# A change to a kernel

A Trainium2 kernel in raw Bass. Each change is traced through the code before it is run; then its result is given, and at the end why.

## The inputs

From the reference program:

~~~python
D_MODEL = 1024
BATCH = 1
SEQ = 512
DEPTH = 1
DEC_BATCH = 1
DEC_SEQ = 512
PAST_LEN = 128
GRID_W = 64
N_MIXERS = 3
EPS = 1e-6
NA_HEADS = 16
NA_HEAD_DIM = D_MODEL // NA_HEADS
NA_MAX_KH = 8
NA_KW = 16
POOL_WINDOWS = (2, 4, 8, 16)
POOL_GROUPS = 4
POOL_GROUP_DIM = D_MODEL // POOL_GROUPS
GLA_HEADS = 4
GLA_DK = D_MODEL // 2
GLA_DV = D_MODEL
GLA_HEAD_K = GLA_DK // GLA_HEADS
GLA_HEAD_V = GLA_DV // GLA_HEADS
GLA_GATE_RANK = 16
GLA_GATE_TAU = 16.0
GLA_CHUNK = 64
GLA_IN_WIDTH = 2 * GLA_DK + 2 * GLA_DV + 2 * GLA_GATE_RANK
N_EXPERTS = 16
EC_CAPACITY = 2
D_EXPERT = 2048
kernel_name = 'hybrid_bidir_encoder_na_pool_gla_ec'
_drawn_inputs = setup_inputs
def setup_inputs(seed: int = 0) -> dict:
    key = jax.random.key(seed)
    ks = jax.random.split(key, 24)
    n_a, n_b, n_c = _mixer_counts()
    nrm = jax.random.normal
    f32 = jnp.float32
    return {
        'x_prompt': nrm(ks[0], (BATCH, SEQ, D_MODEL), f32),
        'x_sample': nrm(ks[1], (DEC_BATCH, DEC_SEQ, D_MODEL), f32),
        'norm_mix_g': 1.0 + 0.02 * nrm(ks[2], (DEPTH, D_MODEL), f32),
        'norm_ffn_g': 1.0 + 0.02 * nrm(ks[3], (DEPTH, D_MODEL), f32),
        'final_norm_g': 1.0 + 0.02 * nrm(ks[4], (D_MODEL,), f32),
        'na_w_qkv': nrm(ks[5], (n_a, D_MODEL, 3 * D_MODEL), f32) * D_MODEL ** -0.5,
        'na_rpb': 0.02 * nrm(ks[6], (n_a, NA_HEADS, 2 * NA_MAX_KH - 1, 2 * NA_KW - 1), f32),
        'na_w_o': nrm(ks[7], (n_a, D_MODEL, D_MODEL), f32) * D_MODEL ** -0.5,
        'pool_w': nrm(ks[8], (n_b, POOL_GROUPS, POOL_GROUP_DIM, POOL_GROUP_DIM), f32) * POOL_GROUP_DIM ** -0.5,
        'pool_scale': 1.0 + 0.02 * nrm(ks[9], (n_b, D_MODEL), f32),
        'gla_w_in': nrm(ks[10], (n_c, D_MODEL, GLA_IN_WIDTH), f32) * D_MODEL ** -0.5,
        'gla_w_gate_f': nrm(ks[11], (n_c, GLA_GATE_RANK, GLA_DK), f32) * GLA_GATE_RANK ** -0.5,
        'gla_b_gate_f': 0.1 * nrm(ks[12], (n_c, GLA_DK), f32),
        'gla_w_gate_b': nrm(ks[13], (n_c, GLA_GATE_RANK, GLA_DK), f32) * GLA_GATE_RANK ** -0.5,
        'gla_b_gate_b': 0.1 * nrm(ks[14], (n_c, GLA_DK), f32),
        'gla_norm_g': 1.0 + 0.02 * nrm(ks[15], (n_c, GLA_DV), f32),
        'gla_w_o': nrm(ks[16], (n_c, GLA_DV, D_MODEL), f32) * GLA_DV ** -0.5,
        'router_w': nrm(ks[17], (DEPTH, D_MODEL, N_EXPERTS), f32) * D_MODEL ** -0.5,
        'moe_w_gate': nrm(ks[18], (DEPTH, N_EXPERTS, D_MODEL, D_EXPERT), f32) * D_MODEL ** -0.5,
        'moe_w_up': nrm(ks[19], (DEPTH, N_EXPERTS, D_MODEL, D_EXPERT), f32) * D_MODEL ** -0.5,
        'moe_w_down': nrm(ks[20], (DEPTH, N_EXPERTS, D_EXPERT, D_MODEL), f32) * D_EXPERT ** -0.5,
    }
def setup_inputs(seed=0):
    import zlib
    import numpy as np
    out = dict(_drawn_inputs(seed))
    spreads = {}
    factors = {'norm_mix_g': 5.91, 'norm_ffn_g': 3.479, 'final_norm_g': 2.87, 'na_rpb': 7.863}
    for name, (base, spread) in spreads.items():
        noise = np.random.default_rng([zlib.crc32(name.encode()), seed]).standard_normal(out[name].shape)
        drawn = base * np.exp(spread * noise) if base else spread * noise
        out[name] = __import__('jax').numpy.asarray(drawn.astype(out[name].dtype))
    for name, factor in factors.items():
        out[name] = (out[name] * factor).astype(out[name].dtype)
    return out
~~~

## The kernel

This version passes the check below. Parts that the changes do not touch are left out, as marked.

~~~python
import numpy as np
import concourse.bass as bass
from concourse import mybir
from contextlib import ExitStack
F32 = mybir.dt.float32
F32R = mybir.dt.float32r
U32 = mybir.dt.uint32
ALU = mybir.AluOpType
ACT = mybir.ActivationFunctionType
AX = mybir.AxisListType
P = 128
D = 1024
T = 512
TRUNKS = 2
GRID_W = 64
ROWS = T // GRID_W
KW = 16
KH = 8
HEADS = 16
HD = D // HEADS
E = 16
CAP = 2 * T // E
F = 2048
EPS = 1e-6
MASKED = -1e30
KC = D // P
TILES = T // P
QCOLS = GRID_W // TILES
WIN = 2 * P
WIN_COL = [min(max(QCOLS * i - KW // 2, 0), GRID_W - WIN // ROWS) for i in range(TILES)]
KIND = [0, 1, 1, 2]
PAIRED = 2
HALF_TILES = TILES // 2
GROUP = 4
GROUPS = HEADS // GROUP
GC = GROUP * HD
RAW_SLOTS = 8
SLOTS = 4
PAIR = 2048
HALF = F // 2
BANK = 512
LINE = 512
FRONT_Q = TRUNKS * GROUPS
GU_PAIRS = 8
# ... lines 45 to 55 left out
SLOT = {"pre": dict(q=0, k=1), "first": dict(v=2, q=3, k=0), "inner": dict(v=1, w=2, q=3, k=0), "last": dict(v=1, w=2, o=3)}
FRONT_PAIRS = TRUNKS * len(PAIRS)
ROUTER_BANKS = (2, 6)
NORM_BANKS = (2, 3, 6, 7)
FIRST_BANKS = (5, 2, 3, 6, 7, 4, 0, 1)
# ... lines 61 to 66 stand in the diff
    if g is None:
        return at
    return at + pre + {"first": 0, "inner": first + (g - 1) * inner, "last": first + (GROUPS - 2) * inner}[stage_name(g)]
def turn(b, g, job):
    jobs = STAGES["pre" if g is None else stage_name(g)]
    at = [n for n, _ in jobs].index(job)
    bank = jobs[at][1]
# ... lines 74 to 78 left out
HT_AFTER = 6
QUARTER = 32
# ... lines 81 to 86 stand in the diff
    wqkv_v = w_qkv.rearrange("(k p) n -> p k n", p=P)
    wo_v = w_o.rearrange("(k p) n -> p k n", p=P)
    with ExitStack() as ctx:
        def sb(name, shape, dt=F32):
            return ctx.enter_context(nc.sbuf_tensor(name, shape, dt))
        def sem(name):
            return ctx.enter_context(nc.semaphore(name))
        ident = sb("ident", [P, P])
        rw = sb("rw", [P, KC, QUARTER])
        adder = sb("adder", [P, E])
        aff = sb("aff", [P, TILES, 2, TRUNKS * E])
# ... lines 98 to 110 left out
        topv = sb("topv", [LISTS, CAP])
        topi = sb("topi", [LISTS, CAP], U32)
        topt_all = sb("topt", [P, 3, CAP], U32)
        gv_all = sb("gv", [P, 2, CAP])
        gi = sb("gi", [LISTS, 2, CAP])
        topt, gv = topt_all[0:LISTS, :, :], gv_all[0:LISTS, :, :]
        pick = topt_all[:, :, 0:TRUNKS * E].bitcast(F32)
        lows = topt_all[:, 0:2, TRUNKS * E:CAP].bitcast(F32)
# ... lines 119 to 124 stand in the diff
            ut_high = front.enter_context(nc.sbuf_tensor("ut_high", [P, KC * T], F32R, align_bytes=LINE))
            ut_rest = front.enter_context(nc.sbuf_tensor("ut_rest", [P, KC * T], F32R, align_bytes=LINE))
        xt_high, xt_rest = sb_line("xt_high", [P, D], F32R), sb_line("xt_rest", [P, D], F32R)
# ... lines 128 to 134 left out
        early = sb_line("early", [P, TILES * D])
        v = sb_line("v", [P, TILES, GC])
        grow = sb_line("grow", [P, D])
        with ExitStack() as attention:
            v_off = attention.enter_context(nc.sbuf_tensor("v_off", [P, TILES - 1, GC], F32, align_bytes=LINE))
            bias_sb = attention.enter_context(nc.sbuf_tensor("bias_sb", [P, 2, 3, WIN], F32, align_bytes=LINE))
            ot_high = attention.enter_context(nc.sbuf_tensor("ot_high", [P, 2, T], F32R, align_bytes=LINE))
            ot_rest = attention.enter_context(nc.sbuf_tensor("ot_rest", [P, 2, T], F32R, align_bytes=LINE))
# ... lines 143 to 145 left out
        kt = early[:, 2 * T:4 * T].rearrange("p (m t) -> p m t", m=2)
        bias_of = (bias_sb, early[:, 4 * T:4 * T + PAIRED * 3 * WIN].rearrange("p (a c k) -> p a c k", a=PAIRED, c=3))
        scores = [arena[:, r, :].rearrange("p (i k) -> p i k", i=TILES) for r in (3, 0)]
# ... lines 149 to 155 stand in the diff
        silu = xh[:, 1, :]
# ... lines 157 to 161 left out
        ps = ctx.enter_context(nc.psum_tensor("ps", [P, 8 * BANK], F32))
        def bank(b, n=1):
            return ps[:, b * BANK:(b + n) * BANK]
# ... lines 165 to 172 left out
        raw_in = [sem(f"raw_in{j}") for j in range(RAW_SLOTS)]
        voff_in = sem("voff_in")
        h_out = sem("h_out")
        u_out = sem("u_out")
        gathered = sem("gathered")
# ... lines 178 to 182 left out
        high_done = sem("high_done")
        rest_done = sem("rest_done")
        pair_used = sem("pair_used")
# ... lines 186 to 195 left out
        scaled = sem("scaled")
# ... lines 197 to 201 left out
        max_done = sem("max_done")
# ... lines 203 to 216 left out
        lg_step = sem("lg_step")
        lexp_done = sem("lexp_done")
        aff_done = sem("aff_done")
        afft_mm = sem("afft_mm")
        top_step = sem("top_step")
# ... lines 222 to 228 stand in the diff
        last_in = sem("last_in")
# ... lines 230 to 248 left out
        def wait_copied(eng, b, g, job):
            bank, before = turn(b, g, job)
            eng.wait_ge(free[bank], before + 1)
# ... lines 252 to 254 left out
        def head_count(b, g):
            return HEADS * b + GROUP * g
        @block.sync
        def _(sp):
# ... lines 259 to 262 left out
            def gate_up_rows(e, h, jj):
                rows_ = (w_gate, w_up)[jj % 2][bass.ds(e * D + (jj // 2) * 2 * P, 2 * P), h * HALF:(h + 1) * HALF]
                return rows_.rearrange("(k p) n -> p k n", p=P)
            def down_rows(e, h, jj):
                return w_down[bass.ds(e * F + h * HALF + jj * 2 * P, 2 * P), :].rearrange("(k p) n -> p k n", p=P)
            def load_pair(e, i, src):
                sp.wait_ge(rest_done, SLOTS * (body_q(e, i) - RAW_SLOTS // SLOTS) + i % SLOTS + 1)
                r = i % RAW_SLOTS
                sp.dma_start(raws[r].rearrange("p (k n) -> p k n", k=src.shape[1]), src).then_inc(raw_in[r], 16)
            def load_first(i):
                if i < SLOTS:
                    return load(FRONT_Q, i, gate_up_rows(0, 0, i))
                if i < SLOTS + 2:
                    sp.wait_ge(voff_in, 32 * TRUNKS * GROUPS)
                elif i == SLOTS + 2:
# ... lines 278 to 283 stand in the diff
                if n >= FRONT_PAIRS:
                    return load_first(n - FRONT_PAIRS)
                what, g = PAIRS[n % len(PAIRS)]
                if what == "w":
                    src = wo_v[:, 2 * g:2 * g + 2, :]
                else:
                    c = "qkv".index(what) * D + g * GC
                    src = wqkv_v[:, :, c:c + GC]
# ... lines 292 to 317 left out
            for b in range(TRUNKS):
# ... lines 319 to 333 left out
                load_bias(b, GROUPS, 1)
# ... lines 335 to 346 stand in the diff
                for n in (2 * c, 2 * c + 1):
                    i = 2 * (n % 2)
                    sp.dma_start(h_rows[c][:, i:i + 2, :], h_dram[2 * n * P:2 * (n + 1) * P, :].rearrange("(i p) d -> p i d", p=P)).then_inc(h_in[n], 16)
                for jj in (2 * c, 2 * c + 1):
                    load_pair(E - 1, GU_PAIRS + D_PAIRS + jj, down_rows(E - 1, 1, jj))
            for t in range(FIN_TILES):
                sp.wait_ge(fin_done, t + 1)
# ... lines 354 to 357 left out
        def _(pool):
# ... lines 359 to 365 left out
            for b in range(TRUNKS):
                if b:
                    pool.wait_ge(u_out, 32 * b)
                    pool.wait_ge(h_out, 16 * b)
                    pool.dma_start(*rows_of(xh, x, b)).then_inc(xh_in, 16)
                if b + 1 < TRUNKS:
                    pool.wait_ge(s_mm, HEADS * (b + 1))
                    for i in range(TILES):
# ... lines 374 to 379 stand in the diff
                pool.dma_start(src, out).then_inc(h_out, 16)
                pool.wait_ge(grow_in, 16)
                for i in range(TILES):
                    pool.wait_ge(scaled, TILES * b + i + 1)
                    nc.gpsimd.tensor_tensor(arena[:, i, :], arena[:, i, :], grow[:, :], ALU.mult).then_inc(xs_done, 1)
                    if i % 2:
                        pool.wait_ge(xs_done, TILES * b + i + 1)
                        out, src = rows_of(arena, u_dram, b, i - 1, i + 1)
# ... lines 388 to 399 stand in the diff
                    gather(e + 1)
                if e:
                    pool.wait_ge(scattered, 16 * e)
                    pool.sem_inc(ys_free, 1)
                pool.wait_ge(ys_done, e + 2)
                pool.indirect_dma_start(h_dram, bass.IndirectOffsetOnAxis(ap=rows[:, e:e + 1], axis=0), ys, None,
                                        compute_op=ALU.add).then_inc(scattered, 16)
# ... lines 407 to 413 left out
        def _(act):
            def high(q, j):
                act.wait_ge(raw_in[j], 16 * (q + 1))
                nc.scalar.copy(w_high[:, j, :], raw[:, j, :]).then_inc(high_done, 1)
# ... lines 418 to 422 left out
            def root(c):
                act.wait_ge(var_done, c + 2)
                cols = slice(TILES * c, TILES * (c + 1) if c < 3 * TRUNKS else TILES * c + 1)
# ... lines 426 to 448 left out
            def next_high(b, g, what, last_job, q):
                wait_full(act, b, g, last_job)
                high(q, SLOT["pre" if g is None else stage_name(g)][what])
# ... lines 452 to 478 left out
            def scale_h(b):
                act.wait_ge(rstd_done, b + 1)
                act.wait_ge(rt_used, TILES * (b + 1))
                for i in range(TILES):
                    at = TILES * (TRUNKS + b) + i
                    nc.scalar.activation(arena[:, i, :], xh[:, i, :], ACT.Copy, scale=rstd[:, at:at + 1]).then_inc(scaled, 1)
            def exp_logits(b):
                act.wait_ge(lg_step, 3 * (b + 1))
                nc.scalar.activation(lg[:, :, :], lg[:, :, :], ACT.Exp).then_inc(lexp_done, 1)
            def group(b, g):
                A = head_count(b, g)
                kind = stage_name(g)
# ... lines 491 to 503 stand in the diff
                    copy_pt(A, 1)
# ... lines 505 to 523 left out
                else:
# ... lines 525 to 527 left out
                    split_ot(A, g, 0)
# ... lines 529 to 535 stand in the diff
            first_root(0)
# ... lines 537 to 544 left out
            for b in range(TRUNKS):
# ... lines 546 to 556 left out
                for i in range(1, TILES - 1):
# ... lines 558 to 563 stand in the diff
                h_squares(b, TILES - 1)
                root(TRUNKS + b)
                copy_part(b, TILES - 1)
                if b + 1 == TRUNKS:
                    exp_logits(b)
# ... lines 569 to 587 stand in the diff
            def hidden_high(s):
                act.wait_ge(ht_mm, s + 1)
                nc.scalar.copy(ht_high[:, :], bank(6, 2)).then_inc(hth_done, 1)
            def result(e, used_by_down):
                act.wait_ge(pair_used, used_by_down)
                act.wait_ge(ys_free, e + 1)
                nc.scalar.activation(ys, bank(4, 2), ACT.Copy, scale=gate_w[:, bass.ds(e, 1)]).then_inc(ys_done, 1)
# ... lines 595 to 606 stand in the diff
            hidden_high(0)
            act.wait_ge(gate_done, TRUNKS)
# ... lines 609 to 646 left out
        def _(dve):
            def rest(q, j, r=None):
                dve.wait_ge(high_done, SLOTS * q + j + 1)
                nc.vector.tensor_tensor(w_rest[:, j, :], raws[j if r is None else r], w_high[:, j, :].bitcast(F32), ALU.subtract).then_inc(rest_done, 1)
# ... lines 651 to 749 left out
            def split_x(b):
                for kc in range(KC):
                    dve.wait_ge(uth_done, KC * b + kc + 1)
                    k = NORM_BANKS[kc % 4] if b else FIRST_BANKS[kc]
                    nc.vector.scalar_tensor_tensor(out=ut_rest[:, kc * T:(kc + 1) * T], in0=bank(k),
                                                   scalar=g_col[:, kc:kc + 1], in1=ut_high[:, kc * T:(kc + 1) * T].bitcast(F32),
                                                   op0=ALU.mult, op1=ALU.subtract).then_inc(utr_done, 1)
            def before_groups(b):
                copy_k(b, None, 0)
                rest(SLOTS * b + 1, 0)
                copy_k(b, None, 1)
            def group(b, g):
# ... lines 762 to 786 stand in the diff
                    rest(at, SLOT[kind]["v"])
# ... lines 788 to 801 left out
                    rest(at, SLOT[kind]["q"])
# ... lines 803 to 810 stand in the diff
                    biased(A, b, g, 3)
# ... lines 812 to 822 left out
                    if b + 1 < TRUNKS:
                        x_squares(b + 1, 3)
# ... lines 825 to 831 stand in the diff
                    add_out(b, g, "o", 5, 7)
# ... lines 833 to 836 left out
                        x_scale(b + 1, 2, 3)
# ... lines 838 to 843 stand in the diff
            rest(0, 0)
            split_x(0)
            for j in range(1, SLOTS):
                rest(0, j)
            before_groups(0)
# ... lines 849 to 854 stand in the diff
            for b in range(TRUNKS):
# ... lines 856 to 878 left out
                nc.vector.reciprocal(lstat[:, b, 2, :], lstat[:, b, 1, :]).then_inc(aff_done, 1)
                dve.wait_ge(aff_done, 3 * b + 2)
                nc.vector.tensor_tensor(aff[:, :, :, b * E:(b + 1) * E],
                                        lg[:, :, :].rearrange("p i (a n) -> p i a n", a=1).broadcast_to([P, TILES, 2, E]),
                                        lstat[:, b, 2, :].rearrange("p (i a n) -> p i a n", a=1, n=1).broadcast_to([P, TILES, 2, E]),
                                        ALU.mult).then_inc(aff_done, 1)
# ... lines 885 to 943 stand in the diff
                dve.wait_ge(hth_done, s + 1)
                nc.vector.tensor_tensor(ht_rest[:, :], bank(6, 2), ht_high[:, :].bitcast(F32), ALU.subtract).then_inc(htr_done, 1)
# ... lines 946 to 954 stand in the diff
            with dve.Fori(0, E - 1) as e:
                rests(e, AHEAD, HT_AFTER)
# ... lines 957 to 998 left out
        def _(pe):
# ... lines 1000 to 1048 left out
            def score(A, b, g, hh):
# ... lines 1050 to 1058 left out
                for i in range(HALF_TILES):
                    tile = HALF_TILES * half + i
                    lo = WIN_COL[tile] * ROWS
                    for a in range(PAIRED):
                        at, on = (HALF_TILES * a + i) * WIN, slice(a * HD, (a + 1) * HD)
# ... lines 1064 to 1073 left out
            def values(A, b, g, hh):
                p, half = hh // 2, hh % 2
                pe.wait_ge(pt_dve, A + hh + 1)
                pe.wait_ge(pt_act, A + hh + 1)
                if half == 0 and not (isinstance(A, int) and A + hh == 0):
                    pe.wait_ge(ot_done, 2 * (GROUPS * b + g) + p)
                if hh == 0:
# ... lines 1081 to 1086 stand in the diff
                    for c in range(2):
                        for a in range(PAIRED):
                            at, head = (HALF_TILES * a + i) * WIN + c * P, PAIRED * p + a
# ... lines 1090 to 1093 left out
            def group(b, g):
                A = head_count(b, g)
                kind = stage_name(g)
# ... lines 1097 to 1132 left out
                    project_t(b, g, "k1", n + 3)
# ... lines 1134 to 1139 stand in the diff
                    score(A, b, g, 3)
# ... lines 1141 to 1150 left out
                    pe.wait_ge(ot_done, 2 * (GROUPS * b + g + 1))
# ... lines 1152 to 1155 left out
                    turn_h(b, 1)
# ... lines 1157 to 1162 stand in the diff
                    project_out(b, g, "o", 7, 8, n + 2)
# ... lines 1164 to 1169 left out
                    quarter_logits(b, 3)
# ... lines 1171 to 1176 stand in the diff
                    if i >= 2:
                        pe.wait_ge((rt_act, rt_dve)[half], TILES * b + i - 1)
                    for kc in range(half * KC // 2, (half + 1) * KC // 2):
# ... lines 1180 to 1182 left out
            def quarter_logits(b, i):
                pe.wait_ge(rw_done, 3)
                pe.wait_ge(rt_act, TILES * b + i + 1)
                for step in range(KC // QUARTERS):
                    if step:
                        pe.wait_ge(rt_dve, TILES * b + i + 1)
                    for j in range(QUARTERS):
                        kc = QUARTERS * step + j
# ... lines 1191 to 1209 left out
            for i in range(TILES):
                pe.wait_ge(xe_done, i + 1)
                for kc in range(KC):
                    last = nc.tensor.transpose(bank(FIRST_BANKS[kc])[:, i * P:(i + 1) * P], early_t[:, i, kc * P:(kc + 1) * P], ident[:, :])
                    if i == TILES - 1:
                        last.then_inc(xt_front, 1)
# ... lines 1216 to 1237 stand in the diff
                    pe.wait_ge(htr_done, before)
                for kc in range(KC):
                    last = nc.tensor.transpose(bank(6, 2)[:, kc * P:(kc + 1) * P], xg[:, kc * P:(kc + 1) * P], ident[:, :])
                    if kc % (KC // 2) == KC // 2 - 1:
                        last.then_inc(xt_mm, 1)
            def gate_up(s, q_of, first=0, end=GU_PAIRS):
                for i in range(first, end):
                    j = i % SLOTS
                    pe.wait_ge(rest_done, SLOTS * q_of(i) + j + 1)
                    for k in range(2):
                        kc = 2 * (i // 2) + k
                        at = slice(kc * P, (kc + 1) * P)
                        last = products([(bank(2 * (i % 2) + n), xt_high[:, at], xt_rest[:, at], *w(j, k * HALF + n * BANK, BANK),
                                          kc == 0, kc == KC - 1) for n in range(2)])
                    last.then_inc(pair_used, 1)
            def down(s, h, q_of, lo, first=0, end=D_PAIRS, lhs=(ht_high, ht_rest)):
                pe.wait_ge(htr_done, s + 1)
                for i in range(lo + first, lo + end):
# ... lines 1256 to 1262 left out
                    last.then_inc(pair_used, 1)
            def hidden_t(s):
                pe.wait_ge(hid_done, s + 1)
                for c in range(HALF // P):
# ... lines 1267 to 1278 stand in the diff
                gate_up(2 * e + 1, at(0))
                rows_t(e + 1, 2 * e + 1)
                pe.wait_ge(ys_done, e + 1)
                down(2 * e, 0, at(0), 8)
                pe.wait_ge(xtr_done, e + 3)
# ... lines 1284 to 1343 left out
~~~

## The check

Each version is built for the chip and then run in the instruction-level simulator with its race detector on. The run must end, and the outputs must be finite and agree with the reference within bounds. A version can fail by a data race, a semaphore race, a deadlock, NaN or inf, wrong values, a read of memory that it has not written, or a refusal by the build. The simulator fills memory that was never written with NaN and refuses most reads of bytes that still belong to an earlier tile.

## Change 1, to the kernel above

~~~diff
--- before.py
+++ after.py
@@ -61,6 +61,8 @@
 K_BANK = 5
 def stage_name(g):
     return {0: "first", GROUPS - 1: "last"}.get(g, "inner") if isinstance(g, int) else "inner"
+def b_last(b, kind):
+    return b + 1 < TRUNKS or kind != "last"
 def jobs_before(b, g, bank):
     pre, first, inner, last = (sum(k == bank for _, k in STAGES[n]) for n in ("pre", "first", "inner", "last"))
     at = b * (pre + first + (GROUPS - 2) * inner + last)
@@ -81,6 +83,10 @@
 QUARTERS = P // QUARTER
 PART_AT = P
 LISTS = 2 * TRUNKS * E
+EARLY_BANK = 5
+LIST_BANKS = (4, 6)
+TABLE_BANKS = (4, 7)
+ROW_BANKS = (6, 4)
 def encoder_kernel(nc, x, g_mix, g_ffn_col, g_ffn, g_fin, w_qkv, bias, w_o, router_w, w_gate, w_up, w_down, identity, y):
     h_dram = nc.dram_tensor("h_rows", [TRUNKS * T, D], F32).ap()
     u_dram = nc.dram_tensor("u_rows", [TRUNKS * T, D], F32).ap()
@@ -119,6 +125,7 @@
         part_lg = gv_all[:, :, :].rearrange("p a s -> p (a s)")
         gate_w = sb("gate_w", [P, E])
         rows = sb("rows", [P, E], U32)
+        first_rows_at = sb("first_rows_at", [CAP, 1], U32)
         def sb_line(name, shape, dt=F32):
             return ctx.enter_context(nc.sbuf_tensor(name, shape, dt, align_bytes=LINE))
         with ExitStack() as front:
@@ -149,7 +156,12 @@
         pt = arena[:, 2, :]
         rt = (v[:, :, :].rearrange("p i n -> p (i n)"), arena[:, 1, :])
         squares_junk = arena[:, 3, :]
-        affw = v_off[0:LISTS, 0, :]
+        lists_at = 4 * T + PAIRED * 3 * WIN
+        affws = (early[0:LISTS, lists_at:lists_at + T // 2], v_off[0:LISTS, 0, :])
+        early_rows = bias_sb[0:CAP, :, :, :].rearrange("p a c k -> p (a c k)")[:, 0:D]
+        early_xt = v_off[:, 1:3, :].rearrange("p a n -> p (a n)")
+        by_trunk = lambda a: a[:, :].rearrange("p (k b t) -> p b k t", k=KC, b=TRUNKS)
+        by_chunk = early_xt.rearrange("p (k t) -> p k t", k=KC)
         xg = xh[:, 0, :]
         raws = [raw[:, j, :] for j in range(SLOTS)] + [raw_more[:, 0, :], raw_more[:, 1, :],
                                                        early[:, 0:PAIR], early[:, PAIR:2 * PAIR]]
@@ -222,7 +234,14 @@
         top_done = sem("top_done")
         route_mm = sem("route_mm")
         route_done = sem("route_done")
+        first_done = sem("first_done")
         gate_done = sem("gate_done")
+        early_in = sem("early_in")
+        early_mm = sem("early_mm")
+        early_xt_done = sem("early_xt_done")
+        early_done = sem("early_done")
+        early_silu = sem("early_silu")
+        first_xt_done = sem("first_xt_done")
         xt_mm, xth_done, xtr_done = sem("xt_mm"), sem("xth_done"), sem("xtr_done")
         silu_done, hid_done = sem("silu_done"), sem("hid_done")
         ht_mm, hth_done, htr_done = sem("ht_mm"), sem("hth_done"), sem("htr_done")
@@ -278,6 +297,7 @@
                     sp.wait_ge(s_mm, HEADS * TRUNKS)
                 else:
                     sp.wait_ge(max_done, TILES * HEADS * TRUNKS)
+                    sp.wait_ge(top_done, 4)
                 src = gate_up_rows(0, 0, i)
                 sp.dma_start(raws[i].rearrange("p (k n) -> p k n", k=src.shape[1]), src).then_inc(raw_in[i], 16)
             def load_nth(n):
@@ -335,12 +355,15 @@
             def load_run(e, i, rows_of, of, h, count):
                 for jj in range(count):
                     load_pair(e, i + jj, rows_of(of, h, jj))
+            for r in range(GU_PAIRS):
+                sp.wait_ge(pair_used, r + 1)
+                src = gate_up_rows(0, 1, r)
+                sp.dma_start(raws[r].rearrange("p (k n) -> p k n", k=src.shape[1]), src).then_inc(raw_in[r], 16)
             with sp.Fori(0, E - 1) as e:
-                load_run(e, 0, gate_up_rows, e, 1, GU_PAIRS)
                 load_run(e, GU_PAIRS, down_rows, e, 0, D_PAIRS)
                 load_run(e, GU_PAIRS + D_PAIRS, gate_up_rows, e + 1, 0, GU_PAIRS)
                 load_run(e, 2 * GU_PAIRS + D_PAIRS, down_rows, e, 1, D_PAIRS)
-            load_run(E - 1, 0, gate_up_rows, E - 1, 1, GU_PAIRS)
+                load_run(e + 1, 0, gate_up_rows, e + 1, 1, GU_PAIRS)
             load_run(E - 1, GU_PAIRS, down_rows, E - 1, 0, D_PAIRS)
             sp.wait_ge(scattered, 16 * (E - 1))
             for c in range(TRUNKS):
@@ -374,6 +397,10 @@
                         if i == 2:
                             pool.wait_ge(max_done, TILES * HEADS * (b + 1))
                         pool.dma_start(early_t[:, i, :], x[(b + 1) * T + i * P:(b + 1) * T + (i + 1) * P, :]).then_inc(xe_in[b + 1][i], 16)
+                if b + 1 == TRUNKS:
+                    pool.wait_ge(route_done, 1)
+                    pool.wait_ge(max_done, TILES * (head_count(b, GROUPS - 1) + PAIRED))
+                    pool.indirect_dma_start(early_rows, None, u_dram[0:T, :], bass.IndirectOffsetOnAxis(ap=rows[0:CAP, 0:1], axis=0)).then_inc(early_in, 16)
                 for k in full:
                     pool.wait_ge(free[k], jobs_before(b + 1, None, k))
                 out, src = rows_of(xh, h_dram, b)
@@ -388,12 +415,16 @@
                         pool.dma_start(src, out).then_inc(u_out, 16)
             load_grow(g_fin)
             def gather(e):
+                if e == 0:
+                    pool.indirect_dma_start(xg[0:CAP, :], None, u_dram, bass.IndirectOffsetOnAxis(ap=first_rows_at[:, :], axis=0)).then_inc(gathered, 16)
+                    return
                 pool.indirect_dma_start(xg, None, u_dram, bass.IndirectOffsetOnAxis(ap=rows[:, e:e + 1], axis=0)).then_inc(gathered, 16)
             pool.sem_inc(ys_free, 1)
             pool.wait_ge(u_out, 32 * TRUNKS)
             pool.wait_ge(h_out, 16 * TRUNKS)
+            pool.wait_ge(first_done, 1)
+            gather(0)
             pool.wait_ge(route_done, TRUNKS)
-            gather(0)
             for e in range(E - 1):
                 if e + 1 < E:
                     pool.wait_ge(xt_mm, 2 * (e + 1))
@@ -491,13 +522,15 @@
                 at = SLOTS * b + g + 1
                 exponentials(A, 0)
                 act.wait_ge(full[K_BANK], jobs_before(b, g, K_BANK))
-                high(at, 1 if kind == "first" else 0)
+                if b_last(b, kind):
+                    high(at, 1 if kind == "first" else 0)
                 copy_v(b, g, 0)
                 exponentials(A, 1)
                 copy_v(b, g, 1)
                 shift_v(b, g)
                 copy_pt(A, 0)
-                next_high(b, g, "v", "v1", at)
+                if b_last(b, kind):
+                    next_high(b, g, "v", "v1", at)
                 if kind == "first":
                     exponentials(A, 2)
                     copy_q(b, g, 0)
@@ -529,7 +562,8 @@
                     copy_pt(A, 2)
                     copy_pt(A, 3)
                     split_ot(A, g, 1)
-                    next_high(b, g, "w", "w7", at)
+                    if b_last(b, kind):
+                        next_high(b, g, "w", "w7", at)
             act.sem_inc(ys_done, 1)
             nc.scalar.preload_act_table(ACT.Sqrt)
             x_squares(0, 0)
@@ -558,6 +592,9 @@
                     copy_part(b, i - 1)
                     copy_h(b, i)
                     h_squares(b, i)
+                    if i == 1 and b + 1 == TRUNKS:
+                        act.wait_ge(early_mm, 1)
+                        nc.scalar.copy(early_xt, bank(EARLY_BANK)).then_inc(early_xt_done, 1)
                 nc.scalar.preload_act_table(ACT.Sqrt)
                 copy_h(b, TILES - 1)
                 copy_part(b, TILES - 2)
@@ -569,19 +606,26 @@
                     scale_h(b)
                 if b + 1 < TRUNKS:
                     split_x(b + 1)
-                next_high(b, GROUPS - 1, "o", "o7", SLOTS * (b + 1))
+                if b + 1 < TRUNKS:
+                    next_high(b, GROUPS - 1, "o", "o7", SLOTS * (b + 1))
                 if b + 1 < TRUNKS:
                     exp_logits(b)
                     scale_h(b)
                     before_groups(b + 1)
             def step_silu(s, used_by_gate_up):
                 act.wait_ge(pair_used, used_by_gate_up)
+                if isinstance(s, int) and s == 0:
+                    nc.scalar.activation(silu[CAP:P, :], ps[0:CAP, 0:HALF], ACT.Silu).then_inc(silu_done, 1)
+                    return
                 nc.scalar.activation(silu, bank(0, 2), ACT.Silu).then_inc(silu_done, 1)
             def rows_high(e):
                 if isinstance(e, int) and e == 0:
                     for n in range(2):
                         act.wait_ge(xt_mm, n + 1)
-                        nc.scalar.copy(xt_high[:, n * BANK:(n + 1) * BANK], bank(6 + n)).then_inc(xth_done, 1)
+                        act.wait_ge(xtr_done, 1)
+                        nc.scalar.copy(early_xt[:, n * WIN:(n + 1) * WIN], bank(ROW_BANKS[n])[:, 0:WIN]).then_inc(first_xt_done, 1)
+                    act.wait_ge(first_xt_done, 2)
+                    nc.scalar.copy(by_trunk(xt_high)[:, 1, :, :], by_chunk).then_inc(xth_done, 1)
                     return
                 act.wait_ge(xt_mm, 2 * (e + 1))
                 nc.scalar.copy(xt_high[:, :], bank(6, 2)).then_inc(xth_done, 1)
@@ -595,12 +639,18 @@
             def highs(e, lo, hi):
                 for i in range(lo, hi):
                     q, before = (FRONT_Q + i // SLOTS, 0) if e is None else (body_q(e, i), body_turn(e, i))
-                    act.wait_ge(pair_used, SLOTS * (q - FRONT_Q - 1) + i % SLOTS + 1)
+                    if not (isinstance(e, int) and e == 0 and i < SLOTS):
+                        act.wait_ge(pair_used, SLOTS * (q - FRONT_Q - 1) + i % SLOTS + 1)
                     act.wait_ge(raw_in[i % RAW_SLOTS], 16 * ((FRONT_Q if i % RAW_SLOTS < SLOTS else 0) + before + 1))
                     nc.scalar.copy(w_high[:, i % SLOTS, :], raws[i % RAW_SLOTS]).then_inc(high_done, 1)
             nc.scalar.preload_act_table(ACT.Silu)
+            act.wait_ge(early_done, 1)
+            act.wait_ge(h_out, 16 * TRUNKS)
+            act.wait_ge(scaled, TILES * TRUNKS)
+            nc.scalar.activation(silu[0:CAP, :], ps[CAP:P, 0:HALF], ACT.Silu).then_inc(early_silu, 1)
+            nc.scalar.copy(by_trunk(xt_high)[:, 0, :, :], by_chunk).then_inc(xth_done, 1)
             rows_high(0)
-            highs(None, SLOTS, GU_PAIRS)
+            act.sem_inc(high_done, GU_PAIRS)
             highs(0, 0, 2)
             step_silu(0, GU_PAIRS - 1)
             highs(0, 2, HT_AFTER)
@@ -762,25 +812,46 @@
                 A = head_count(b, g)
                 kind = stage_name(g)
                 at = SLOTS * b + g + 1
+                picking = b if isinstance(g, int) and b + 1 == TRUNKS else 0
                 biased(A, b, g, 0)
                 normalise_rows(A, 0)
-                rest(at, 1 if kind == "first" else 0)
+                if picking and kind == "first":
+                    fill_lists(0)
+                if picking and kind == "last":
+                    best_eight(0, 6)
+                if b_last(b, kind):
+                    rest(at, 1 if kind == "first" else 0)
                 biased(A, b, g, 1)
                 normalise_rows(A, 1)
+                if picking and kind == "last":
+                    best_eight(0, 7)
+                    tables(0)
                 copy_pt(A, 0)
                 if kind == "first":
                     biased(A, b, g, 2)
                     rest(at, SLOT[kind]["v"])
+                    if picking:
+                        best_eight(0, 0)
                     normalise_rows(A, 2)
                     copy_pt(A, 1)
+                    if picking:
+                        best_eight(0, 1)
                     biased(A, b, g, 3)
                     normalise_rows(A, 3)
+                    if picking:
+                        best_eight(0, 2)
                     copy_k(b, g, 0)
                     split_ot(b, g, 0)
+                    if picking:
+                        best_eight(0, 3)
                     copy_pt(A, 2)
                     copy_pt(A, 3)
+                    if picking:
+                        best_eight(0, 4)
                     rest(at, SLOT[kind]["q"])
                     copy_k(b, g, 1)
+                    if picking:
+                        best_eight(0, 5)
                     split_ot(b, g, 1)
                 elif kind == "inner":
                     add_out(b, g, "w", 0, 1)
@@ -803,8 +874,11 @@
                     copy_k(b, g, 1)
                 else:
                     biased(A, b, g, 2)
+                    if picking:
+                        merge(0)
                     add_out(b, g, "w", 0, 1)
-                    rest(at, SLOT[kind]["v"])
+                    if b_last(b, kind):
+                        rest(at, SLOT[kind]["v"])
                     add_out(b, g, "w", 1, 2)
                     normalise_rows(A, 2)
                     copy_pt(A, 1)
@@ -825,7 +899,8 @@
                         mean_square(b + 1)
                     copy_h(b, 0)
                     add_out(b, g, "o", 3, 5)
-                    rest(at, SLOT[kind]["w"])
+                    if b_last(b, kind):
+                        rest(at, SLOT[kind]["w"])
                     copy_h(b, 1)
                     if b + 1 < TRUNKS:
                         one_over_rms(b + 1, True)
@@ -838,6 +913,50 @@
                     add_out(b, g, "o", 7, 8)
                     if b + 1 < TRUNKS:
                         x_scale(b + 1, 3, 4)
+            count = 0
+            n = TRUNKS * E
+            def link(instruction):
+                nonlocal count
+                count += 1
+                instruction.then_inc(top_step, 1)
+                dve.wait_ge(top_step, count)
+            def fill_lists(b):
+                dve.wait_ge(afft_mm, b + 1)
+                for h in range(2):
+                    half = slice(h * ROWS // 2, (h + 1) * ROWS // 2)
+                    link(nc.vector.tensor_copy(affws[b][h * n:(h + 1) * n, :].rearrange("e (r i c) -> e r i c", r=ROWS // 2, i=TILES),
+                                               bank(LIST_BANKS[b])[h * n:(h + 1) * n, :].rearrange("e (i c r) -> e r i c", i=TILES, r=ROWS)[:, half, :, :]))
+            def best_eight(b, k):
+                best = topv[:, 8 * k:8 * k + 8]
+                link(nc.vector.max(best, affws[b]))
+                link(nc.vector.max_index(topi[:, 8 * k:8 * k + 8], best, affws[b]))
+                if k + 1 < CAP // 8:
+                    link(nc.vector.match_replace(affws[b], best, affws[b], -1.0))
+            def tables(b):
+                link(nc.vector.tensor_scalar(topt[:, 0, :], topi[:, :], GRID_W - 1, ROWS.bit_length() - 1, ALU.bitwise_and, ALU.logical_shift_left))
+                link(nc.vector.tensor_scalar(topt[:, 1, :], topi[:, :], GRID_W.bit_length() - 1, None, ALU.logical_shift_right))
+                link(nc.vector.tensor_tensor(topt[:, 2, :], topt[:, 0, :], topt[:, 1, :], ALU.bitwise_or))
+                for table, src in ((gv, topv), (gi, topt[:, 2, :])):
+                    for h in range(2):
+                        lists = slice(h * n, (h + 1) * n)
+                        order = src[lists, :] if h == 0 else src[lists, ::-1]
+                        nc.vector.tensor_copy(table[lists, :, :], order.rearrange("e (a s) -> e a s", a=1).broadcast_to([n, 2, CAP])).then_inc(top_done, 1)
+            def merge(b):
+                dve.wait_ge(route_mm, b + 1)
+                merged = bank(TABLE_BANKS[b])[:, 0:4 * n].rearrange("p (k h n) -> p k h n", k=2, h=2)
+                (low_v, low_i), (high_v, high_i) = (lows[:, 0, :], lows[:, 1, :]), (merged[:, 0, 1, :], merged[:, 1, 1, :])
+                link(nc.vector.tensor_copy(lows[:, :, :], merged[:, :, 0, :]))
+                link(nc.vector.tensor_tensor(pick[:, 0, :], high_v, low_v, ALU.is_gt))
+                link(nc.vector.scalar_tensor_tensor(out=pick[:, 1, :], in0=high_i, scalar=float(ROWS // 2), in1=low_i, op0=ALU.add, op1=ALU.subtract))
+                link(nc.vector.tensor_tensor(pick[:, 2, :], pick[:, 0, :], pick[:, 1, :], ALU.mult))
+                if b:
+                    nc.vector.scalar_tensor_tensor(out=first_rows_at[:, :], in0=pick[0:CAP, 2, b * E:b * E + 1], scalar=float(b * T),
+                                                   in1=low_i[0:CAP, b * E:b * E + 1], op0=ALU.add, op1=ALU.add).then_inc(first_done, 1)
+                on, of = slice(b * CAP, (b + 1) * CAP), slice(b * E, (b + 1) * E)
+                nc.vector.scalar_tensor_tensor(out=rows[on, :], in0=pick[on, 2, of], scalar=float(b * T), in1=low_i[on, of],
+                                               op0=ALU.add, op1=ALU.add).then_inc(route_done, 1)
+                nc.vector.tensor_tensor(gate_w[on, :], high_v[on, of], low_v[on, of], ALU.max).then_inc(gate_done, 1)
+                dve.wait_ge(gate_done, b + 1)
             for i in (1, 3):
                 x_squares(0, i)
                 first_over_rms(i - 1)
@@ -849,6 +968,7 @@
             nc.vector.memset(rw[:, :, E:QUARTER], 0.0).then_inc(rw_done, 1)
             dve.wait_ge(const_in, 16 * 2)
             nc.vector.tensor_reduce(adder[:, :], ident[:, :].rearrange("p (j n) -> p n j", j=QUARTERS)[:, 0:E, :], AX.X, ALU.add).then_inc(rw_done, 1)
+            nc.vector.memset(aff[:, :, :, :], 0.0)
             dve.wait_ge(rw_in, 16 * 2)
             nc.vector.tensor_tensor(rw[:, :, 0:E], rw[:, :, 0:E], gf_col[:, :].rearrange("p (k a) -> p k a", a=1).broadcast_to([P, KC, E]),
                                     ALU.mult).then_inc(rw_done, 1)
@@ -885,59 +1005,18 @@
                 dve.wait_ge(aff_done, 3 * b + 3)
                 if b + 1 < TRUNKS:
                     before_groups(b + 1)
-            count = 0
-            def link(instruction):
-                nonlocal count
-                count += 1
-                instruction.then_inc(top_step, 1)
-                dve.wait_ge(top_step, count)
-            dve.wait_ge(afft_mm, 1)
-            n = TRUNKS * E
-            for h in range(2):
-                half = slice(h * ROWS // 2, (h + 1) * ROWS // 2)
-                link(nc.vector.tensor_copy(affw[h * n:(h + 1) * n, :].rearrange("e (r i c) -> e r i c", r=ROWS // 2, i=TILES),
-                                           bank(0)[h * n:(h + 1) * n, :].rearrange("e (i c r) -> e r i c", i=TILES, r=ROWS)[:, half, :, :]))
+            fill_lists(1)
             for k in range(CAP // 8):
-                best = topv[:, 8 * k:8 * k + 8]
-                link(nc.vector.max(best, affw))
-                link(nc.vector.max_index(topi[:, 8 * k:8 * k + 8], best, affw))
-                if k + 1 < CAP // 8:
-                    link(nc.vector.match_replace(affw, best, affw, -1.0))
-            link(nc.vector.tensor_scalar(topt[:, 0, :], topi[:, :], GRID_W - 1, ROWS.bit_length() - 1, ALU.bitwise_and, ALU.logical_shift_left))
-            link(nc.vector.tensor_scalar(topt[:, 1, :], topi[:, :], GRID_W.bit_length() - 1, None, ALU.logical_shift_right))
-            link(nc.vector.tensor_tensor(topt[:, 2, :], topt[:, 0, :], topt[:, 1, :], ALU.bitwise_or))
-            for table, src in ((gv, topv), (gi, topt[:, 2, :])):
-                for h in range(2):
-                    lists = slice(h * n, (h + 1) * n)
-                    order = src[lists, :] if h == 0 else src[lists, ::-1]
-                    nc.vector.tensor_copy(table[lists, :, :], order.rearrange("e (a s) -> e a s", a=1).broadcast_to([n, 2, CAP])).then_inc(top_done, 1)
-            dve.wait_ge(route_mm, 1)
-            merged = bank(1)[:, 0:4 * n].rearrange("p (k h n) -> p k h n", k=2, h=2)
-            (low_v, low_i), (high_v, high_i) = (lows[:, 0, :], lows[:, 1, :]), (merged[:, 0, 1, :], merged[:, 1, 1, :])
-            link(nc.vector.tensor_copy(lows[:, :, :], merged[:, :, 0, :]))
-            link(nc.vector.tensor_tensor(pick[:, 0, :], high_v, low_v, ALU.is_gt))
-            link(nc.vector.scalar_tensor_tensor(out=pick[:, 1, :], in0=high_i, scalar=float(ROWS // 2), in1=low_i, op0=ALU.add, op1=ALU.subtract))
-            link(nc.vector.tensor_tensor(pick[:, 2, :], pick[:, 0, :], pick[:, 1, :], ALU.mult))
-            for b in range(TRUNKS):
-                on, of = slice(b * CAP, (b + 1) * CAP), slice(b * E, (b + 1) * E)
-                nc.vector.scalar_tensor_tensor(out=rows[on, :], in0=pick[on, 2, of], scalar=float(b * T), in1=low_i[on, of],
-                                               op0=ALU.add, op1=ALU.add).then_inc(route_done, 1)
-            for b in range(TRUNKS):
-                on, of = slice(b * CAP, (b + 1) * CAP), slice(b * E, (b + 1) * E)
-                nc.vector.tensor_tensor(gate_w[on, :], high_v[on, of], low_v[on, of], ALU.max).then_inc(gate_done, 1)
-            dve.wait_ge(gate_done, TRUNKS)
+                best_eight(1, k)
+            tables(1)
+            merge(1)
             def step_hidden(s):
                 if isinstance(s, int) and s == 0:
                     dve.wait_ge(pair_used, GU_PAIRS)
+                    dve.wait_ge(early_silu, 1)
                 dve.wait_ge(silu_done, s + 1)
                 nc.vector.tensor_tensor(hid, bank(2, 2), silu, ALU.mult).then_inc(hid_done, 1)
             def rows_rest(e):
-                if isinstance(e, int) and e == 0:
-                    for n in range(2):
-                        at = slice(n * BANK, (n + 1) * BANK)
-                        dve.wait_ge(xth_done, n + 1)
-                        nc.vector.tensor_tensor(xt_rest[:, at], bank(6 + n), xt_high[:, at].bitcast(F32), ALU.subtract).then_inc(xtr_done, 1)
-                    return
                 dve.wait_ge(xth_done, e + 2)
                 nc.vector.tensor_tensor(xt_rest[:, :], bank(6, 2), xt_high[:, :].bitcast(F32), ALU.subtract).then_inc(xtr_done, 1)
             def hidden_rest(s):
@@ -946,9 +1025,10 @@
             def rests(e, lo, hi):
                 for i in range(lo, hi):
                     rest(FRONT_Q + i // SLOTS if e is None else body_q(e, i), i % SLOTS, i % RAW_SLOTS)
-            rows_rest(0)
-            rest(FRONT_Q, SLOT["last"]["o"])
-            rests(None, SLOTS, GU_PAIRS)
+            dve.sem_inc(rest_done, GU_PAIRS)
+            for b in range(TRUNKS):
+                dve.wait_ge(xth_done, b + 1)
+                nc.vector.tensor_tensor(by_trunk(xt_rest)[:, b, :, :], by_chunk, by_trunk(xt_high)[:, b, :, :].bitcast(F32), ALU.subtract).then_inc(xtr_done, 1)
             rests(0, 0, 2)
             step_hidden(0)
             rests(0, 2, AHEAD)
@@ -1081,6 +1161,10 @@
                     wait_copied(pe, b, g, "v0")
                     wait_copied(pe, b, g, "v1")
                     pe.wait_ge(voff_in, 32 * (GROUPS * b + g + 1))
+                if isinstance(A, int) and A + hh == HEADS:
+                    pe.wait_ge(top_step, 2)
+                if isinstance(A, int) and A + hh == 2 * HEADS - GROUP:
+                    pe.wait_ge(gate_done, 1)
                 for i in range(HALF_TILES):
                     tile = HALF_TILES * half + i
                     row = WIN_COL[tile] * ROWS
@@ -1134,6 +1218,8 @@
                 else:
                     score(A, b, g, 2)
                     pe.wait_ge(ot_done, 2 * (GROUPS * b + g))
+                    if b + 1 == TRUNKS:
+                        turn_tables(0)
                     project_out(b, g, "w", 0, 2, n + 1)
                     values(A, b, g, 0)
                     turn_probabilities(A, 1)
@@ -1157,6 +1243,8 @@
                     project_out(b, g, "o", 5, 6, n + 2)
                     logits(b, 0)
                     project_out(b, g, "o", 6, 7, n + 2)
+                    if b + 1 == TRUNKS:
+                        turn_early_rows(b)
                     quarter_logits(b, 1)
                     turn_h(b, 2)
                     turn_h(b, 3, (0,))
@@ -1171,6 +1259,41 @@
                     if b + 1 < TRUNKS:
                         turn_x(b + 1, 2, KC)
                     logits(b, 3)
+            def turn_lists(b):
+                pe.wait_ge(aff_done, 3 * (b + 1))
+                for i in range(TILES):
+                    last = nc.tensor.transpose(bank(LIST_BANKS[b])[0:LISTS, i * P:(i + 1) * P], aff[:, i, :, :].rearrange("p h e -> p (h e)"), ident[:, :])
+                last.then_inc(afft_mm, 1)
+            def turn_tables(b):
+                pe.wait_ge(top_done, 4 * (b + 1))
+                for k, table in enumerate((gv, gi)):
+                    last = nc.tensor.transpose(bank(TABLE_BANKS[b])[:, k * LISTS:(k + 1) * LISTS], table[:, :, :].rearrange("e a s -> e (a s)"),
+                                               ident[0:LISTS, 0:LISTS])
+                last.then_inc(route_mm, 1)
+            def turn_early_rows(b):
+                pe.wait_ge(early_in, 16)
+                wait_copied(pe, b, GROUPS - 1, "o4")
+                for kc in range(KC):
+                    last = nc.tensor.transpose(bank(EARLY_BANK)[:, kc * CAP:(kc + 1) * CAP], early_rows[:, kc * P:(kc + 1) * P], ident[0:CAP, 0:CAP])
+                last.then_inc(early_mm, 1)
+            def whole_gate_up(kc, gate_at, up_at):
+                i, k = 2 * (kc // 2), kc % 2
+                lhs = early_xt[:, kc * CAP:(kc + 1) * CAP]
+                for n in range(2):
+                    cols = slice(k * HALF + n * BANK, k * HALF + (n + 1) * BANK)
+                    gate = nc.tensor.matmul(bank(n)[gate_at, :], lhs, raws[i][:, cols], start=kc == 0, stop=kc == KC - 1)
+                    up = nc.tensor.matmul(bank(2 + n)[up_at, :], lhs, raws[i + 1][:, cols], start=kc == 0, stop=kc == KC - 1)
+                return gate, up
+            def early_gate_up(kc):
+                for r in (2 * (kc // 2), 2 * (kc // 2) + 1):
+                    pe.wait_ge(raw_in[r], 16 * ((FRONT_Q if r < SLOTS else 0) + 1))
+                return whole_gate_up(kc, slice(CAP, P), slice(0, CAP))
+            def first_gate_up(first, end):
+                for kc in range(first, end):
+                    gate, up = whole_gate_up(kc, slice(0, CAP), slice(CAP, P))
+                    if kc % 2:
+                        gate.then_inc(pair_used, 1)
+                        up.then_inc(pair_used, 1)
             def turn_h(b, i, halves=(0, 1)):
                 for half in halves:
                     wait_copied(pe, b, GROUPS - 1, f"o{2 * i + half}")
@@ -1216,22 +1339,29 @@
             before_groups(0)
             for b in range(TRUNKS):
                 if b:
-                    pe.wait_ge(lg_step, 3 * b)
+                    turn_lists(0)
                 group(b, 0)
                 with pe.Fori(1, GROUPS - 1) as g:
                     group(b, g)
                 group(b, GROUPS - 1)
                 if b + 1 < TRUNKS:
                     before_groups(b + 1)
-            pe.wait_ge(aff_done, 3 * TRUNKS)
-            for i in range(TILES):
-                last = nc.tensor.transpose(bank(0)[0:LISTS, i * P:(i + 1) * P], aff[:, i, :, :].rearrange("p h e -> p (h e)"), ident[:, :])
-            last.then_inc(afft_mm, 1)
-            pe.wait_ge(top_done, 4)
-            for k, table in enumerate((gv, gi)):
-                last = nc.tensor.transpose(bank(1)[:, k * LISTS:(k + 1) * LISTS], table[:, :, :].rearrange("e a s -> e (a s)"),
-                                           ident[0:LISTS, 0:LISTS])
-            last.then_inc(route_mm, 1)
+            pe.wait_ge(early_xt_done, 1)
+            wait_copied(pe, TRUNKS - 1, GROUPS - 1, "o6")
+            wait_copied(pe, TRUNKS - 1, GROUPS - 1, "o7")
+            early_gate_up(0)
+            turn_lists(1)
+            for kc in range(1, KC):
+                _, last = early_gate_up(kc)
+            last.then_inc(early_done, 1)
+            turn_tables(1)
+            def first_rows():
+                pe.wait_ge(gathered, 16)
+                for kc in range(KC):
+                    n, at = kc // (KC // 2), kc % (KC // 2) * CAP
+                    last = nc.tensor.transpose(bank(ROW_BANKS[n])[:, at:at + CAP], xg[0:CAP, kc * P:(kc + 1) * P], ident[0:CAP, 0:CAP])
+                    if kc % (KC // 2) == KC // 2 - 1:
+                        last.then_inc(xt_mm, 1)
             def rows_t(e, before):
                 pe.wait_ge(gathered, 16 * (e + 1))
                 if before is not None:
@@ -1267,12 +1397,13 @@
                     last = nc.tensor.transpose(bank(6, 2)[:, c * P:(c + 1) * P], hid[:, c * P:(c + 1) * P], ident[:, :])
                 last.then_inc(ht_mm, 1)
             for _ in range(24):
-                nc.tensor.transpose(bank(2)[:, 0:P], ident[:, :], ident[:, :])
-            rows_t(0, None)
-            pe.wait_ge(xtr_done, 1)
-            gate_up(0, lambda i: FRONT_Q + i // SLOTS, 0, GU_PAIRS // 2)
+                nc.tensor.transpose(bank(EARLY_BANK)[:, 0:P], ident[:, :], ident[:, :])
+            first_rows()
+            pe.wait_ge(first_xt_done, 1)
+            first_gate_up(0, KC // 2)
+            pe.wait_ge(first_xt_done, 2)
+            first_gate_up(KC // 2, KC)
             pe.wait_ge(xtr_done, 2)
-            gate_up(0, lambda i: FRONT_Q + i // SLOTS, GU_PAIRS // 2, GU_PAIRS)
             hidden_t(0)
             with pe.Fori(0, E - 1) as e:
                 at = lambda s: lambda i: body_q(e, s + i)
~~~

### Trace

1. Hunks in order.
 - `b_last`, bank constants, `first_rows_at` [64,1], `affws`, `early_rows` (over `bias_sb`), `early_xt` (over `v_off`), and new semaphores.
 - SP: slot 7 also waits `top_done` 4. Expert 0's second-half loads wait on `pair_used`.
 - Pool: early gather of trunk 0's expert-0 rows, and a 64-row `gather(0)`.
 - ACT: skips the last four `high`s, copies `early_xt`, splits silu in two, and adds `sem_inc(high_done, 8)`.
 - DVE: top-64 lists per trunk inside trunk 1's groups, `merge(b)`, `memset(aff)`, and `sem_inc(rest_done, 8)`.
 - PE: `turn_lists`, `turn_tables`, `turn_early_rows`, `early_gate_up`, `first_gate_up`, and guards in `values`.

2. Places. `lists_at` = 2048 + 1536 = 3584, and the list takes 256 columns, to 3840 of `early`'s 4096. `kt` ends at 2048 and the early bias at 3584, so the groups leave it alone. Does the slot 7 load (`early` 2048..4096) overwrite it? `sp.wait_ge(top_done, 4)` follows the last linked `max_index` of `best_eight(0, 7)`, so the list is dead by then. Trunk 1's x tiles in `early_t` were read by PE ahead of `turn_lists(0)`, and `fill_lists(0)` waits `afft_mm` 1.

3. First list pass. With trunk 1 unrouted, `aff` columns 16..31 need a writer: `nc.vector.memset(aff[:, :, :, :], 0.0)` is it. The memset carries no increment. VectorE is a strict FIFO per the Trainium skill's PSUM page, and PE waits `aff_done` 3, raised by a much later VectorE instruction. Conflicting VectorE instructions are not safe without a wait or an explicit drain, but here self-waits stand between. Trunk 1's write to those columns needs logits that PE issues after `turn_lists(0)`, and DVE has also waited `afft_mm` 1.

4. Bank 4 in trunk 1. `turn_lists(0)` writes it before `group(1, 0)`. Could `values` overwrite it unread? At A+hh = 16, PE waits `top_step` 2, the two copies of `fill_lists(0)`. At A+hh = 28 it waits `gate_done` 1, the end of `merge(0)`. `turn_tables(0)` stands behind `ot_done` 14, so group 2's values are out. Other uses of bank 4 are in left-out lines.

5. Cycle in the last group? DVE runs scores 0 and 1, `tables(0)`, score 2, then `merge(0)`. PE issues score 2 before `turn_tables(0)`, which waits `top_done` 4, raised before DVE needs score 2. `merge(0)` then finds `route_mm` 1, and PE's `values(A, b, g, 0)` finds `gate_done` 1. No circle.

6. Table reuse. `gv` shares bytes with `part_lg`. `copy_part` for trunk 1 writes after PE logits that follow `turn_tables(0)`, while `tables(1)` follows trunk 1's softmax. `topt`, `lows` and `pick` overlap, but `merge` waits `route_mm` after `tables`, and ends with `dve.wait_ge(gate_done, b + 1)`. `merged` is [128,128], so partitions 0..63 hold trunk 1's indices too. `first_rows_at` reading `pick[0:CAP, 2, 16:17]` is therefore right.

7. Early gather. Does `early_rows` overwrite live bias? Pool waits `max_done` 4*(28+2) = 120, the first pair of the last group. That pair's bias is `bias_sb`; the second pair uses `early`. Trunk 0's `u_dram` rows are behind `u_out` 32, and `rows[0:64]` behind `route_done` 1. Later bias loads by SP are only partly printed. PE waits `early_in` 16 and `o4`, then ACT copies bank 5 into `v_off[:, 1:3]`. PE's last `values` reads of `v_off` precede those transposes in order. `affws[1]` uses `v_off[:, 0]`, which is disjoint.

8. ACT waits `early_mm` at i = 1. Before `turn_early_rows` PE needs o6 issued and `logits(b, 0)`; `copy_part(b, 0)` precedes the wait on ACT. Nothing printed on that path needs a later ACT instruction.

9. Early products. Trunk 0's gate goes to partitions 64..127 of banks 0,1 and its up to 0..63 of banks 2,3. Trunk 1 takes the opposite halves. `silu[0:CAP]` reads `ps[CAP:P]` and `silu[CAP:P]` reads `ps[0:CAP]`, so `hid` pairs each up with its own gate. Does the second `start` erase the first half? The Trainium skill's PSUM page says that `first_mm` clears bits, not data, on the quadrants written; halves at 64 share no quadrant.

10. Bank 0/1 collision of ACT with PE? PE's `first_gate_up` waits `first_xt_done` 1, which ACT raises after `early_silu`'s read. The last silu waits `pair_used` 7, raised by the last gate product at kc 7; the remaining up product writes bank 3 only. DVE waits `pair_used` 8 and `early_silu` 1.

11. `early_gate_up(0)` writes banks 0..3 before `turn_lists(1)` waits `aff_done` 6. Could trunk 1's logits still be unread there? `o6` and `o7` are waited. The rt banks are drained before `quarter_logits(3)` ends. Which bank holds trunk 1's final logits is in left-out lines. If one of banks 0..3 holds them, this is a race; bank 6 is safe, since `turn_lists(1)` waits. The printed lines do not decide it.

12. `early_xt` reuse. ACT waits `early_done` before its `xt_high` copy. `rows_high(0)` waits `xtr_done` 1, so DVE's trunk 0 remainder is read before the overwrite. The trunk 1 copy waits `first_xt_done` 2, and DVE then waits `xth_done` 2. PE waits `xtr_done` 2 before `hidden_t(0)`, and experts from 1 on keep `e + 2`.

13. Counts. `high_done`: 8 front rounds × 4 = 32, plus 8 = 40; body q 10 slot 0 awaits 41. `rest_done` matches, and SP's first body pair i = 8 waits 4*10 + 1 = 41. `pair_used` reaches 8, two per odd kc; raw 0 is reloaded at 1, after its last gate product, and raw 1 at 2. Can the bulk increments satisfy an old wait? By then PE has passed all front rests, and SP has loaded every pair that `early_gate_up` read, before `route_mm` 2. `highs(0, 0..3)` drop their `pair_used` wait, but `raw_in` follows SP's `pair_used` wait, and `w_high`'s last users are earlier on PE.

14. Banks 6 and 4 for `first_rows`: `gathered` 16 follows `first_done`, hence the list read of bank 6. Bank 4 was drained earlier. Bank 7 is read by `merge(1)`, which precedes `hid`. The `xt_mm` total is 2, so `gather(1)` and the body's counts hold. `xg` and `silu` lie in `xh`, guarded by `h_out` 32, with `u_out` 64 for the gather and `scaled` 8 for ACT.

15. Operands: `merge` takes at most one PSUM input per instruction, transposes use a 64×64 identity on 64 partitions, and outputs start at 0, 32 or 64. `first_rows_at` costs 4 bytes a partition.

16. No fault follows from the printed lines. The riskiest new access is `early_gate_up(0)` into banks 0..3; `wait_copied` on `o6` and `o7` plus the rt waits close all but the unseen logits bank. If it fails, a race there is the likeliest form. The forecast is a pass.

Verdict before the run: it passes the check (chance of passing: 69 in 100).

### Result

The version passed the check.

## Why change 1 passed

A near version read memory that it had not written, or went out of bounds:

~~~text
RuntimeError: Attempt to read data for sbuf tensor xt_high (id: 33) accessed memory that's potentially conflicting with
  - ut_high (line 132, 
~~~

From that version to this one:

~~~diff
--- before.py
+++ after.py
@@ -161,4 +161,6 @@
         early_rows = bias_sb[0:CAP, :, :, :].rearrange("p a c k -> p (a c k)")[:, 0:D]
         early_xt = v_off[:, 1:3, :].rearrange("p a n -> p (a n)")
+        by_trunk = lambda a: a[:, :].rearrange("p (k b t) -> p b k t", k=KC, b=TRUNKS)
+        by_chunk = early_xt.rearrange("p (k t) -> p k t", k=KC)
         xg = xh[:, 0, :]
         raws = [raw[:, j, :] for j in range(SLOTS)] + [raw_more[:, 0, :], raw_more[:, 1, :],
@@ -240,4 +242,5 @@
         early_done = sem("early_done")
         early_silu = sem("early_silu")
+        first_xt_done = sem("first_xt_done")
         xt_mm, xth_done, xtr_done = sem("xt_mm"), sem("xth_done"), sem("xtr_done")
         silu_done, hid_done = sem("silu_done"), sem("hid_done")
@@ -620,5 +623,8 @@
                     for n in range(2):
                         act.wait_ge(xt_mm, n + 1)
-                        nc.scalar.copy(early_xt[:, n * WIN:(n + 1) * WIN], bank(ROW_BANKS[n])[:, 0:WIN]).then_inc(xth_done, 1)
+                        act.wait_ge(xtr_done, 1)
+                        nc.scalar.copy(early_xt[:, n * WIN:(n + 1) * WIN], bank(ROW_BANKS[n])[:, 0:WIN]).then_inc(first_xt_done, 1)
+                    act.wait_ge(first_xt_done, 2)
+                    nc.scalar.copy(by_trunk(xt_high)[:, 1, :, :], by_chunk).then_inc(xth_done, 1)
                     return
                 act.wait_ge(xt_mm, 2 * (e + 1))
@@ -643,4 +649,5 @@
             act.wait_ge(scaled, TILES * TRUNKS)
             nc.scalar.activation(silu[0:CAP, :], ps[CAP:P, 0:HALF], ACT.Silu).then_inc(early_silu, 1)
+            nc.scalar.copy(by_trunk(xt_high)[:, 0, :, :], by_chunk).then_inc(xth_done, 1)
             rows_high(0)
             act.sem_inc(high_done, GU_PAIRS)
@@ -1020,5 +1027,7 @@
                     rest(FRONT_Q + i // SLOTS if e is None else body_q(e, i), i % SLOTS, i % RAW_SLOTS)
             dve.sem_inc(rest_done, GU_PAIRS)
-            dve.sem_inc(xtr_done, 2)
+            for b in range(TRUNKS):
+                dve.wait_ge(xth_done, b + 1)
+                nc.vector.tensor_tensor(by_trunk(xt_rest)[:, b, :, :], by_chunk, by_trunk(xt_high)[:, b, :, :].bitcast(F32), ALU.subtract).then_inc(xtr_done, 1)
             rests(0, 0, 2)
             step_hidden(0)
@@ -1391,8 +1400,9 @@
                 nc.tensor.transpose(bank(EARLY_BANK)[:, 0:P], ident[:, :], ident[:, :])
             first_rows()
-            pe.wait_ge(xth_done, 1)
+            pe.wait_ge(first_xt_done, 1)
             first_gate_up(0, KC // 2)
-            pe.wait_ge(xth_done, 2)
+            pe.wait_ge(first_xt_done, 2)
             first_gate_up(KC // 2, KC)
+            pe.wait_ge(xtr_done, 2)
             hidden_t(0)
             with pe.Fori(0, E - 1) as e:
~~~

Expert 0's first half no longer multiplies from `xt_high`; it uses `early_xt`. Its second half still does: `gate_up(2 * e + 1, at(0))` at e = 0 reads `xt_high` and `xt_rest`. That is where the change could most easily break.

The near version wrote neither tensor for expert 0. `rows_high(0)` copied only into `early_xt`, raising `xth_done` twice, and `dve.sem_inc(xtr_done, 2)` supplied the other count. The semaphore totals were right without data behind them. Its message names a read of `xt_high` conflicting with `ut_high`, the front tensor whose bytes were not yet replaced. The reader is not printed; likely it is that `gate_up`. The deciding rule, from the message and the stated check, is that such a read is refused.

Here ACT copies `by_chunk` into both halves of `by_trunk(xt_high)`, and DVE subtracts into `by_trunk(xt_rest)`. Each tensor gets 8 × 2 × 64 = 1024 columns, trunk 0 in columns 0 to 63 of each 128-column chunk, matching `rows` and `hid`. `act.wait_ge(xtr_done, 1)` keeps trunk 0's `early_xt` until DVE has used it, `act.wait_ge(first_xt_done, 2)` completes trunk 1's copy, and `pe.wait_ge(xtr_done, 2)` precedes the body. The pass settles nothing about the chip.

The trace in hindsight. The forecast was right. Step 12 decided it only in part: it orders the `early_xt` reuse, both `xt_high` copies, the remainders and PE's wait for `xtr_done` 2. It never names their reader, `gate_up(2 * e + 1, at(0))`, nor asks whether all 1024 columns are written; step 16 put the main risk in banks 0 to 3 instead.

No step that the verdict rests on proved false. Two are worded too widely: in step 1, only trunk 0's lists are picked inside trunk 1's groups, and `fill_lists(1)` and `best_eight(1, k)` follow them; in step 15, `turn_lists` uses the whole `ident[:, :]` on 128 partitions, not a 64×64 identity. Recounted and sound: 3584 to 3840, 120, 14, 40 and 41, and 7 then 8 for `pair_used`.

Steps 4, 7 and 11 leaned on left-out lines (bank 4's other uses, bias loads, the logits bank). The pass shows no fault from them in the simulator.

To carry over. When a first trip is given its own operand buffer, list every later reader of the old buffer and check that data, not just a semaphore count raised by `sem_inc`, reaches all its columns first.
